# A change to a kernel

A Trainium2 kernel in raw Bass. Each change is traced through the code before it is run; then its result is given, and at the end why.

## The inputs

From the reference program:

~~~python
D_MODEL = 1024
BATCH = 1
SEQ = 256
DEPTH = 2
GRID_W = 64
CTX_LEN = 256
EPS = 1e-6
N_MOD = 6
HEAD_DIM = 64
N_Q_HEADS = 8
N_KV_HEADS = 2
Q_PER_KV = N_Q_HEADS // N_KV_HEADS
WINDOW = 128
ATTN_BLOCK = 128
BAND = 3 * ATTN_BLOCK
ROPE_BASE = 10000.0
FNET_GROUPS = 4
FNET_GROUP_DIM = 128
FNET_WIDTH = FNET_GROUPS * FNET_GROUP_DIM
HYENA_WIDTH = 512
HYENA_ORDER = 2
SHORT_CONV = 3
FILTER_EMB = 33
FILTER_BANDS = (FILTER_EMB - 1) // 2
FILTER_HIDDEN = 64
DECAY_TARGET = 1e-2
FAST_DECAY_PCT = 0.3
SLOW_DECAY_PCT = 1.5
ATTN_WIDTH = N_Q_HEADS * HEAD_DIM
KV_WIDTH = N_KV_HEADS * HEAD_DIM
N_BRANCHES = 3
Q_OFF = 0
K_OFF = Q_OFF + ATTN_WIDTH
V_OFF = K_OFF + KV_WIDTH
F_OFF = V_OFF + KV_WIDTH
H_OFF = F_OFF + FNET_WIDTH
G_OFF = H_OFF + (HYENA_ORDER + 1) * HYENA_WIDTH
IN_WIDTH = G_OFF + N_BRANCHES * D_MODEL
N_EXPERTS = 16
N_GROUPS = 4
EXPERTS_PER_GROUP = N_EXPERTS // N_GROUPS
TOP_K = 2
EXPERT_FF = 1024
EXPERT_BLOCK = 128
~~~

The reference program's inputs, by name, type and shape:

~~~text
x: float32 [1, 256, 1024]
c: float32 [1, 1024]
ctx: float32 [1, 256, 1024]
c_ctx: float32 [1024]
w_mod: float32 [2, 1024, 6144]
b_mod: float32 [2, 6144]
norm_mix: float32 [2, 1024]
norm_ffn: float32 [2, 1024]
w_in: float32 [2, 1024, 5888]
attn_sink: float32 [2, 8]
conv_w: float32 [2, 3, 1536]
conv_b: float32 [2, 1536]
filt_w1: float32 [2, 33, 64]
filt_b1: float32 [2, 64]
filt_freq: float32 [2, 64]
filt_w2: float32 [2, 64, 64]
filt_b2: float32 [2, 64]
filt_w3: float32 [2, 64, 2048]
hyena_bias: float32 [2, 2, 512]
w_branch_attn: float32 [2, 512, 1024]
w_branch_fnet: float32 [2, 512, 1024]
w_branch_hyena: float32 [2, 512, 1024]
w_out: float32 [2, 1024, 1024]
w_router: float32 [1024, 16]
b_router: float32 [16]
w_exp_gate: float32 [2, 16, 1024, 1024]
w_exp_up: float32 [2, 16, 1024, 1024]
w_exp_down: float32 [2, 16, 1024, 1024]
norm_final: float32 [1024]
~~~

## The kernel

This version passes the check below. Parts that the changes do not touch are left out, as marked.

~~~python
from contextlib import ExitStack
import concourse.bass as bass
from concourse import mybir
F32 = mybir.dt.float32
F32R = mybir.dt.float32r
I32 = mybir.dt.int32
ALU = mybir.AluOpType
ACT = mybir.ActivationFunctionType
AX = mybir.AxisListType
P = 128
D = 1024
KB = D // P
SEQ = 256
# ... lines 14 to 37 left out
C_ID, C_TRI, C_ONE = 0, 128, 256
C_DFT = 384
C_INV = C_DFT + 2 * 6 * P
# ... lines 41 to 54 left out
    T = tokens_of(l)
    out = [("row", 0), ("row", 1)]
    for tb in T:
# ... lines 58 to 66 left out
    T = tokens_of(l)
    S = list(range(len(T) // 2))
# ... lines 69 to 78 left out
        for tb in T:
            job("act", "in", l, c, tb)
        for tb in late_rows(l) if c == "x2" else ():
            for half in range(2):
                job("dve", "hT", l, 0, tb, half)
    for tb in T:
        job("act", "in", l, "q", tb)
    for tb in range(4):
        job("act", "in", l, "kv", tb)
    for tb in T:
        job("act", "in", l, "f", tb)
    for tb in range(4):
        job("act", "kT", l, tb)
    for tb in T:
# ... lines 93 to 116 left out
    for tb in T:
# ... lines 118 to 125 left out
    for tb in T:
        for half in range(2):
# ... lines 128 to 156 left out
def hybrid_kernel(nc, A, out):
# ... lines 158 to 167 left out
    DONE = {n: i + 1 for i, n in enumerate(order)}
# ... lines 169 to 192 left out
        for key, _, _ in mix[n_mix:until]:
# ... lines 194 to 203 left out
    with ctx:
        def sb(name, shape, dt=F32):
            return ctx.enter_context(nc.sbuf_tensor(name, shape, dt))
        def sem(name):
            return ctx.enter_context(nc.semaphore(name))
        bank = [ctx.enter_context(nc.psum_tensor(f"bank{i}", [P, 512], F32)) for i in range(8)]
# ... lines 210 to 214 left out
        hT = sb("hT", [P, KB, 512])
        work_at = -(-nc.sbuf_base // 32) * 32
        work = sb("work", [P, 8192])
# ... lines 218 to 220 left out
        ident = const[:, C_ID:C_ID + P]
        tri = const[:, C_TRI:C_TRI + P]
        ones = const[:, C_ONE:C_ONE + P]
        dft = const[:, C_DFT:C_INV].rearrange("p (t b m) -> p t b m", t=2, b=6)
# ... lines 225 to 232 left out
        hT_flat = hT[:, :, :].rearrange("p k n -> p (k n)")
# ... lines 234 to 250 left out
        decay = [t.rearrange("p (i n) -> p i n", i=2) for t in (mixed[:, 1024:2048], work[:, 6144:7168])]
        feats = [mixed[0:33, 2304:2560], work[0:33, 7168:7424]]
        w1 = [mixed[0:33, 2048:2112], work[0:33, 7424:7488]]
        w2 = [mixed[0:64, 2112:2240], work[0:64, 7488:7616]]
        rnorm = [mixed[:, 2560:3072], mixed[:, 5120:5632]]
        zero_i = mixed[:, 2240:2240 + ROWS_PER_PART].bitcast(I32)
        zeros = mixed[0:4, 5632:5632 + 3 * HY]
        scale_shift = work[:, 0:4096].rearrange("p (s j n) -> p s j n", s=2, j=2)
        A_bc, B_bc = scale_shift[:, :, 0, :], scale_shift[:, :, 1, :]
# ... lines 260 to 266 stand in the diff
        stage = work[:, 0:3072].rearrange("p (i j n) -> p i j n", i=2, j=3)
        Yspec = work[:, 0:4096].rearrange("p (s b n) -> p s b n", s=2, b=4)
        hy_tmp = work[:, 4096:5120].rearrange("p (i n) -> p i n", i=2)
        rope_tmp = work[:, 4096:5120].rearrange("p (i n) -> p i n", i=2)
        krow = work[:, 5120:5632].rearrange("p (t n) -> p t n", t=4)
        conv_w = [mixed[:, at:at + 2048].rearrange("p (j n) -> p j n", j=4) for at in (5120, 3072)]
        qrow = work[:, 6144:8192].rearrange("p (t n) -> p t n", t=4)
# ... lines 274 to 288 left out
        ys = work[:, 2048:4096].rearrange("p (i n) -> p i n", i=2)
        over_xT = work[:, 0:1024].rearrange("p (k n) -> p k n", k=KB)
# ... lines 291 to 299 left out
        unit_first = [ring[:, 3 * HALF:4 * HALF], work[:, 0:UNIT], work[:, UNIT:2 * UNIT], work[:, 2 * UNIT:3 * UNIT],
                      hT_flat[:, 0:UNIT], hT_flat[:, UNIT:2 * UNIT], ring[:, 4 * HALF:5 * HALF],
                      ring[:, 5 * HALF:6 * HALF]]
        unit_ride = [work[:, 6144:6144 + UNIT], work[:, 0:UNIT], work[:, UNIT:2 * UNIT]]
# ... lines 304 to 359 left out
        mm_done = sem("mm_done")
        act_took = sem("act_took")
# ... lines 362 to 373 left out
        rows_ready = sem("rows_ready")
        filt_loaded = [sem(f"filt_loaded{i}") for i in range(DEPTH)]
        taps_loaded = [sem(f"taps_loaded{i}") for i in range(DEPTH)]
        four_loaded = sem("four_loaded")
# ... lines 378 to 402 left out
        conv_done = sem("conv_done")
        spec_ready = sem("spec_ready")
# ... lines 405 to 440 left out
        T_BEFORE = [0, 4]
        SQUARES = [0, 4, 8, 12, 14]
        ROOTS = [0, 1, 5, 7, 9]
        ROWS_AT = {(0, 0): 0, (0, 1): 4, (1, 0): 8, (1, 1): 12}
# ... lines 445 to 500 left out
        def _(sp):
# ... lines 502 to 505 left out
            def conv_weights(l, c):
                if c == 2:
                    sp.wait_ge(conv_done, 3 * T_BEFORE[l] + len(tokens_of(l)))
                w, loaded = conv_w[c % 2], convw_loaded[c % 2]
                sp.dma_start(w[:, 0:3, :], A["conv_w"][l, :, c * HY:(c + 1) * HY].partition_broadcast(P)).then_inc(loaded, 16)
                sp.dma_start(w[:, 3, :], A["conv_b"][l, c * HY:(c + 1) * HY].partition_broadcast(P)).then_inc(loaded, 16)
            def conv_rows(l, c, s):
# ... lines 513 to 515 left out
                for tt in range(2):
                    if i >= 2:
                        sp.wait_ge(conv_done, i - 1)
                    if late_rows(l) and c == 0 and tt == 1:
                        sp.wait_ge(rows_ready, ROWS_AT[l, 0] + 4)
# ... lines 521 to 527 left out
            for u in range(KB):
# ... lines 529 to 533 left out
                if u == 3:
                    sp.dma_start(const[:, :], A["k_const"]).then_inc(const_loaded, 16)
            owner[3] = (unit_used, 1)
            n = 0
            for l in range(DEPTH):
                until = layer_start[l + 1] if l + 1 < DEPTH else len(mix)
                while n < until:
# ... lines 541 to 555 left out
                    if key[0] == "in":
                        seqs = range(len(tokens_of(l)) // 2)
                        if key[2] == "x1":
                            sp.wait_ge(mm_done, DONE[("hT", l, 0, 0, 0)])
# ... lines 560 to 579 left out
                def load(e, p):
                    i = position(e, p) % N_RAW
                    if isinstance(e, int) and e == 0 and p < N_RAW:
                        wait_place(i)
                        if i // 2 == 2:
                            sp.wait_ge(mm_done, DONE[("o", l, 1, tokens_of(l)[-1])])
# ... lines 586 to 624 left out
        def _(pool):
# ... lines 626 to 633 left out
            def bias_rows(g):
                l, part = GROUPS[g]
                bias, scale = group_stage(g)
                for j in range(4):
                    c = 4 * part + j
                    pool.dma_start(bias[32 * j:32 * (j + 1), :], A["b_mod"][l, c * CH:(c + 1) * CH].partition_broadcast(32))\
                        .then_inc(mod_bias_loaded, 16)
                    if j in SCALE_ROWS[part]:
                        norm_g = A["norm_ffn" if part else "norm_mix"][l, (c % 2) * CH:(c % 2 + 1) * CH]
# ... lines 643 to 656 left out
            pool.dma_start(x[:, 0:2, :], A["x"][0].rearrange("(t p) n -> p t n", p=P)).then_inc(x_loaded, 16)
            pool.dma_start(x[:, 2:4, :], A["ctx"][0].rearrange("(t p) n -> p t n", p=P)).then_inc(x_loaded, 16)
# ... lines 659 to 664 left out
            for r in (0, SEQ + 1):
# ... lines 666 to 676 left out
                    pool.dma_start(spec_dram[l, :, o * 5 * HY:(o + 1) * 5 * HY],
                                   made_spectra[l][:, o, :, :].rearrange("p b n -> p (b n)")).then_inc(spec_stored[o], 16)
            store_spectra(0)
# ... lines 680 to 687 stand in the diff
                u0, u1 = UNITS_BEFORE[l + 1], UNITS_BEFORE[l + 2]
                pool.wait_ge(mm_done, DONE[("qT", l, T[-1])])
                load_unit(l, u0)
                pool.wait_ge(mm_done, DONE[("fy", l, len(T) // 2 - 1, 3)])
                pool.dma_start(hy_bias, A["hyena_bias"][l].partition_broadcast(P)).then_inc(bias_loaded, 16)
                pool.wait_ge(mm_done, DONE[("pv", l, T[-1], NH // NKV - 1)])
                bias_rows(u0 // KB)
                pool.wait_ge(y_ready, 2 * (T_BEFORE[l] + len(T)))
                pool.wait_ge(mm_done, DONE[("c", l, 1, len(T) // 2 - 1, 1)])
# ... lines 697 to 707 left out
                pool.wait_ge(mm_done, DONE[("g", l, 2, 1, T[-1])])
                x_src = A["x"][0] if l == 0 else x_dram
                pool.dma_start(x[:, 0:2, :], x_src.rearrange("(t p) n -> p t n", p=P)).then_inc(x_loaded, 16)
                if len(T) > 2:
                    pool.dma_start(x[:, 2:4, :], A["ctx"][0].rearrange("(t p) n -> p t n", p=P)).then_inc(x_loaded, 16)
# ... lines 713 to 717 left out
                for k, tb in enumerate(T):
# ... lines 719 to 721 left out
                    pool.wait_ge(rows_ready, ROWS_AT[l, 1] + k + 1)
                    pool.dma_start(h2_of[l][tb * P:(tb + 1) * P, :], h2row[k]).then_inc(h2_stored[k % 2], 16)
                for b in range(2):
                    pool.wait_ge(h2_stored[b], 16 * (T_BEFORE[l] + len(T)) // 2)
# ... lines 726 to 733 left out
                pool.wait_ge(scattered, 16 * 2 * (T_BEFORE[l] + len(T)))
# ... lines 735 to 810 left out
            pool.dma_start(final_w, A["norm_final"].partition_broadcast(P)).then_inc(final_loaded, 16)
            pool.wait_ge(final_loaded, 16)
        @block.scalar
        def _(act):
            took = [0]
            def take(name):
                assert taker[name] == "act" and TAKEN[name] == took[0] + 1, name
                took[0] += 1
                act.wait_ge(mm_done, DONE[name])
                return bank[(DONE[name] - 1) % N_BANK]
            act.dma_start(c_raw[:, 0, :], A["c"].rearrange("o (p k) -> p (o k)", p=P)).then_inc(c_loaded, 16)
            act.dma_start(c_raw[:, 1, :], A["c_ctx"].rearrange("(p k) -> p k", p=P)).then_inc(c_loaded, 16)
            act.dma_start(frow_id, A["k_const"][0:3 * DEPTH, C_ID:C_ID + 3 * DEPTH]).then_inc(fcol_loaded, 16)
            for i, name in enumerate(("filt_b1", "filt_freq", "filt_b2")):
                for half in range(2):
                    act.dma_start(frows[DEPTH * i:DEPTH * (i + 1), half, :], A[name]).then_inc(fcol_loaded, 16)
# ... lines 827 to 843 left out
            def split_high(key):
                c = SPLIT_NO[key]
                s, v = slot_at[key]
                for q in range(4):
# ... lines 848 to 853 left out
                    else:
                        if q < 3:
                            act.wait_ge(split_used, 3 * (c - 1) + q + 1)
                        else:
                            act.wait_ge(mm_done, DONE[SPLIT[c - 1][1]])
# ... lines 859 to 861 left out
            def high_parts(l, tb, half, name, out_sem):
                act.wait_ge(mm_done, DONE[name])
# ... lines 864 to 882 left out
            def filter_step(l, g):
# ... lines 884 to 887 left out
                if g in (2, 3):
                    o = g - 2
                    for sign in (1, 0):
                        for tt in range(2):
                            act.wait_ge(dve_took, TAKEN[("f3", l, o, sign, tt)])
# ... lines 893 to 903 left out
            for l in range(DEPTH):
                T = tokens_of(l)
                Lb = NE * l
                if l:
                    squares(2 * l, range(2), lambda k: act.wait_ge(combined, T_BEFORE[l - 1] + k + 1))
# ... lines 909 to 916 left out
                def late_square(tb):
                    act.wait_ge(combined, T_BEFORE[l - 1] + tb + 1)
# ... lines 919 to 923 left out
                for c, name in enumerate(("v", "x1", "x2")):
                    ahead = split_high(("in", l, ("x1", "x2", "q")[c]))
                    begin, end = (len(T) - 1, len(T)) if c == 0 else (0, len(T) // 2)
# ... lines 927 to 975 left out
                act.wait_ge(conv_done, 3 * T_BEFORE[l] + 2 * len(T))
# ... lines 977 to 988 left out
                for s in range(len(T) // 2):
                    for g in range(5):
                        if g < 4:
                            b = take(("fp", l, s, g))
                            nc.scalar.activation(pq[:, g % 2, :], b[:, :], ACT.Copy).then_inc(act_took, 1)
                        if g > 0:
                            b = take(("fy", l, s, g - 1))
                            nc.scalar.activation(yfT[:, g - 1, s * SEQ:(s + 1) * SEQ], b[:, 0:SEQ], ACT.Copy)\
                                .then_inc(act_took, 1)
                pairs = head_pairs(l)
                pb = NH // NKV * T_BEFORE[l]
                for i in range(len(pairs) + 2):
                    if i < len(pairs):
# ... lines 1002 to 1018 left out
                for br in range(3):
                    for n in range(2):
# ... lines 1021 to 1029 left out
                        if n == 0:
                            w = len(T) * P
                            if br:
                                act.wait_ge(mm_done, DONE[("b", l, br - 1, 1, T[-1])])
# ... lines 1034 to 1058 left out
                def high(e, p):
                    pos = position(e, p)
                    i = pos % N_RAW
                    if isinstance(e, int):
                        n = ready_at(e, p) - 1
                        act.wait_ge(slot_loaded[i], 16 * (loaded[i] + n // N_RAW + 1))
                    else:
                        act.wait_ge(slot_loaded[i], e * 32 + 16 * (loaded[i] + (p - 4 - i) // N_RAW + 1))
                    if isinstance(e, int) and ready_at(e, p) <= N_SPLIT:
                        act.wait_ge(dve_took, TAKEN[("o", l, 1, T[-1])])
                    else:
# ... lines 1070 to 1082 stand in the diff
                        nc.scalar.activation(xsT_hi[:, par, 4 * half:4 * half + 4, :],
                                             bank[2 + half][:, :].rearrange("p (k n) -> p k n", k=4), ACT.Copy)\
                            .then_inc(xt_hi, 1)
                def gate(e):
                    act.wait_ge(w_used, ready_at(e, 3) + Wb)
                    if isinstance(e, int) and e == 0:
                        for b in range(2):
                            act.wait_ge(h2_stored[b], 16 * (T_BEFORE[l] + len(T)) // 2)
                    if not (isinstance(e, int) and e + Lb == 0):
                        act.wait_ge(h_done, e * 2 + 2 * Lb)
                    for n in range(2):
                        nc.scalar.activation(silu[:, n, :], bank[2 + 2 * n][:, :], ACT.Silu).then_inc(silu_done, 1)
                def expert(e, par):
                    for p in range(turns(e)):
                        if p + 2 < turns(e):
                            high(e, p + 2)
# ... lines 1099 to 1102 left out
                        if p == min(9, turns(e) - 1):
                            for half in range(2):
                                act.wait_ge(ht_mm, e * 2 + (2 * Lb + half + 1))
                                nc.scalar.activation(hexpT_hi[:, par, 4 * half:4 * half + 4, :],
                                                     bank[6 + half][:, :].rearrange("p (k n) -> p k n", k=4), ACT.Copy)\
# ... lines 1108 to 1110 left out
                def high_next(e, p):
                    if isinstance(e, int) and e == NE - 1:
                        high(NE, 8 + p)
                    else:
                        high(e + 1, p)
# ... lines 1116 to 1154 left out
            squares(4, range(2), lambda k: act.wait_ge(combined, T_BEFORE[1] + k + 1))
            root(4, 0, 2)
        @block.vector
        def _(dve):
# ... lines 1159 to 1164 left out
            def take(name):
                assert taker[name] == "dve" and TAKEN[name] == took[0] + 1, name
                took[0] += 1
                dve.wait_ge(mm_done, DONE[name])
# ... lines 1169 to 1204 left out
            def taps(l, o):
                pm = filt_pm[l][o]
                dve.wait_ge(taps_loaded[l], 48)
                for sign in (1, 0):
                    for tt in range(2):
                        b = take(("f3", l, o, sign, tt))
                        TT(pm[:, sign, tt, :], b[:, :], decay[l][:, tt, :], ALU.mult).then_inc(dve_took, 1)
                        yield
                sizes = filt_abs[l][o]
                for tt in range(2):
                    dve.wait_ge(diff_abs, 8 * l + 4 * o + 2 + tt + 1)
                    TT(sizes[1][:, tt, :], sizes[0][:, tt, :], sizes[1][:, tt, :], ALU.max).then_inc(abs_ready, 1)
# ... lines 1217 to 1276 left out
            def modulated(row, k, tb):
                link(nc.vector.scalar_tensor_tensor(out=row, in0=x[:, tb, :], scalar=stat[:, 3, k:k + 1],
                                                    in1=A_bc[:, tb // 2, :], op0=ALU.mult, op1=ALU.mult))
                TT(row, row, B_bc[:, tb // 2, :], ALU.add).then_inc(rows_ready, 1)
            def first_norm(l):
# ... lines 1282 to 1286 left out
                for tb in T:
                    if tb >= 2:
                        dve.wait_ge(mm_done, DONE[("hT", l, 0, tb - 2, 1)])
# ... lines 1290 to 1296 left out
            def late_norm(l, low):
                inverse_rms(2 * l, 2, 2, 1)
                for tb in late_rows(l):
                    next(low)
                    dve.wait_ge(mm_done, DONE[("hT", l, 0, tb - 2, 1)])
                    modulated(hrow[:, tb % 2, :], tb, tb)
            def combine(l, k, tb):
# ... lines 1304 to 1306 left out
                dve.wait_ge(scaled, T_BEFORE[l] + k + 1)
# ... lines 1308 to 1312 left out
                dve.wait_ge(combined, T_BEFORE[l] + k + 1)
# ... lines 1314 to 1332 left out
            for l in range(DEPTH):
                T = tokens_of(l)
                nt = len(T)
                def convolve(c):
                    i = 3 * T_BEFORE[l] + c * nt
                    dve.wait_ge(convw_loaded[c % 2], 32 * ((2 * l + c // 2 if c % 2 == 0 else l) + 1))
                    for tb in T:
# ... lines 1340 to 1345 left out
                        TT(zt, zt, conv_w[c % 2][:, 3, :], ALU.add).then_inc(conv_done, 1)
                        i += 1
                        dve.wait_ge(conv_done, i)
# ... lines 1349 to 1369 left out
                low = split_low(("in", l, "x1"))
                if late_rows(l):
# ... lines 1372 to 1375 left out
                    low = split_low(("in", l, "x2"))
                    late_norm(l, low)
                    steps_of(low, 2)
                    low = split_low(("in", l, "q"))
# ... lines 1380 to 1384 left out
                    low = split_low(("in", l, "kv"))
# ... lines 1386 to 1389 left out
                    low = split_low(("in", l, "f"))
# ... lines 1391 to 1397 left out
                else:
# ... lines 1399 to 1402 left out
                    low = split_low(("in", l, "x2"))
# ... lines 1404 to 1408 left out
                    for c, name in ((1, "q"), (2, "kv")):
                        conv = convolve(c)
                        low = split_low(("in", l, name))
# ... lines 1412 to 1422 left out
                dve.wait_ge(mm_done, DONE[("fy", l, nt // 2 - 1, 3)])
# ... lines 1424 to 1427 left out
                def row_sums(i):
                    dve.wait_ge(exp_done, 2 * (pb + i + 1))
                    link(nc.vector.reciprocal(inv_row[:, i % 4, :], row_sum[:, i % 4, :]))
                    if i >= 2:
                        dve.wait_ge(mm_done, DONE[("pt", l, *pairs[i - 2], 1)])
                    TT(inv_sum[:, i % 2, :, :], ident.unsqueeze(1).broadcast_to([P, NKV, P]),
                       inv_row[:, i % 4, :].unsqueeze(2).broadcast_to([P, NKV, P]), ALU.mult).then_inc(sum_ready, 1)
                for i in range(len(pairs) + 3):
                    if i < len(pairs):
                        tb, j = pairs[i]
                        nk = 512 if tb < 2 else 256
                        if i >= 3:
                            dve.wait_ge(mm_done, DONE[("pt", l, *pairs[i - 3], 1)])
# ... lines 1441 to 1463 left out
                for o in range(2):
                    for s in range(nt // 2):
                        for half in range(2):
# ... lines 1467 to 1469 left out
                            if half == 0 and o:
                                dve.wait_ge(mm_done, DONE[("c", l, 0, s, 1)])
# ... lines 1472 to 1480 left out
                            TT(yi, yi, hy_tmp[:, 1, :], ALU.add).then_inc(spec_ready, 1)
                            dve.wait_ge(spec_ready, 2 * (o * (nt // 2) + s) + half + 1 + 2 * T_BEFORE[l])
                    for s in range(nt // 2):
                        for tt in range(2):
# ... lines 1485 to 1488 left out
                            TT(hy_tmp[:, tt, :], b[:, :], hy_tmp[:, tt, :], ALU.add).then_inc(dve_took, 1)
                            dve.wait_ge(dve_took, took[0])
                            TT(y, hy_tmp[:, tt, :], z[:, tb, 1 + o, :], ALU.mult).then_inc(y_ready, 1)
                        dve.wait_ge(y_ready, 2 * T_BEFORE[l] + o * nt + 2 * (s + 1))
                for br in range(3):
# ... lines 1494 to 1507 left out
                    low = split_low(("g", l, br + 1, 0) if br < 2 else ("o", l, 0))
                    for n in range(2):
# ... lines 1510 to 1514 left out
                        for tb in T:
# ... lines 1516 to 1531 left out
                            else:
                                ins.then_inc(merged_ready, 1)
                                dve.wait_ge(merged_ready, 2 * T_BEFORE[l] + n * nt + T.index(tb) + 1)
                low = split_low(("o", l, 1))
                for tb in T:
                    for half in range(2):
                        low_parts(l, tb, half, ("mT", l, tb, half), mT_lo, mT_high, 2 * T_BEFORE[l] + 2 * tb + half + 1)
                    for _ in range(4 // nt):
                        next(low)
# ... lines 1541 to 1565 left out
                def low(e, p):
                    pos = position(e, p)
                    dve.wait_ge(hi_done, ready_at(e, p) + Wb)
# ... lines 1569 to 1575 stand in the diff
                    w44 = wins.rearrange("p (q j i) -> p q j i", j=4, i=4)
                    ups = rt4[:, 1:5, :].rearrange("p a b -> p (a b)")[:, 0:4 * k].rearrange("p (q i) -> p q i", i=4)
                    downs = rt[:, 14, 0:4 * k].rearrange("p (q i) -> p q i", i=4)
# ... lines 1579 to 1601 left out
                b = take(("cnt", l))
# ... lines 1603 to 1622 left out
                link(nc.vector.tensor_reduce(rt1[:, 2, 0:nt], r16(12), AX.X, ALU.max))
                link(nc.vector.tensor_reduce(rt1[:, 3, 0:nt], r16(12), AX.X, ALU.add))
                link(TT(rt1[:, 3, 0:nt], rt1[:, 3, 0:nt], rt1[:, 2, 0:nt], ALU.subtract))
# ... lines 1626 to 1631 stand in the diff
                nc.vector.tensor_reduce(most[:, :], b[:, 0:NE], AX.X, ALU.max).then_inc(dve_took, 1)
                def shares():
                    link(TT(r(10), r(0), r(9), ALU.mult))
# ... lines 1635 to 1654 left out
                def low_next(e, p):
                    if isinstance(e, int) and e == NE - 1:
                        low(NE, 8 + p)
                    else:
                        low(e + 1, p)
                def take_ys(e, par):
# ... lines 1661 to 1663 left out
                    for n in range(2):
                        nc.vector.tensor_copy(ys[:, par, n * CH:(n + 1) * CH], bank[n][:, :]).then_inc(ys_took, 1)
                def hidden(e):
# ... lines 1667 to 1670 left out
                    for n in range(2):
                        TT(hexp[:, n, :], bank[3 + 2 * n][:, :], silu[:, n, :], ALU.mult).then_inc(h_done, 1)
# ... lines 1673 to 1716 left out
                with dve.If(busiest > P):
                    dve.wait_ge(ys_stored[0], 8 * (Lb + NE))
                    with dve.Fori(0, OVER_BLOCKS[l] * NE) as k:
                        dve.wait_ge(o["s"], k + 1)
                        for n in range(2):
                            t = TT(hexp[:, n, :], bank[3 + 2 * n][:, :], silu[:, n, :], ALU.mult)
                        t.then_inc(o["h"], 1)
                        dve.wait_ge(o["d"], k + 1)
                        for n in range(2):
                            t = nc.vector.tensor_copy(ys[:, 0, n * CH:(n + 1) * CH], bank[n][:, :])
                        t.then_inc(o["ys"], 1)
                if l + 1 < DEPTH:
                    low = split_low(("in", l + 1, "v"))
                    hidden_layer(l + 1, 1, lambda: next(low))
                    made = taps(l + 1, 0)
                    for _ in low:
# ... lines 1733 to 1751 left out
        def _(pe):
            at = [0]
            def begin(*name):
                i = at[0]
                assert order[i] == name, (order[i], name)
                if i >= N_BANK:
                    old = order[i - N_BANK]
                    pe.wait_ge(act_took if taker[old] == "act" else dve_took, TAKEN[old])
                at[0] += 1
# ... lines 1761 to 1766 stand in the diff
                return ins
            unit = [0]
            def modulation():
# ... lines 1770 to 1778 left out
                for j in range(4):
                    ins = nc.tensor.matmul(bank[MOD_BANK][32 * j:32 * (j + 1), :],
# ... lines 1781 to 1786 left out
            def taps(l, o):
                pe.wait_ge(hid_ready, l + 1)
                pe.wait_ge(taps_loaded[l], 48)
                for sign in (1, 0):
                    for tt in range(2):
                        b = begin("f3", l, o, sign, tt)
                        mm(b[:, :], hid[l][:, 3 - sign, tt * P:(tt + 1) * P], w3[l][:, o, :], True, True).then_inc(mm_done, 1)
            def tap_norm(l, o):
                pe.wait_ge(abs_ready, 4 * l + 2 * o + 2)
                b = begin("fn", l, o)
                for tt in range(2):
                    ins = mm(b[:, :], ones, filt_abs[l][o][1][:, tt, :], tt == 0, tt == 1)
                ins.then_inc(mm_done, 1)
            def tap_spectra(l, o):
                for k, (blk, sign) in enumerate(((FR0, 0), (FR1, 0), (FIZ, 1), (FI1, 1), (FRN, 0))):
                    b = begin("fk", l, o, k)
                    for tt in range(2):
                        ins = mm(b[:, :], dft[:, tt, blk, :], filt_pm[l][o][:, sign, tt, :], tt == 0, tt == 1)
                    ins.then_inc(mm_done, 1)
            def filter_step(l, g):
                if g == 0:
                    pe.wait_ge(filt_loaded[l], 64)
                    b = begin("fl", l, 1)
                    if l:
                        b = bank[EARLY_BANK]
                    mm(b[0:64, 0:SEQ], w1[l], feats[l], True, True).then_inc(mm_done, 1)
                elif g == 1:
                    pe.wait_ge(sin_out, 2 * l + 1)
                    b = begin("fl", l, 2)
                    mm(b[:, 0:SEQ], w2[l], hid[l][0:64, 2, :], True, True).then_inc(mm_done, 1)
# ... lines 1817 to 1825 left out
            b = begin("fc")
            mm(b[:, 0:3 * DEPTH], frows.rearrange("p h n -> p (h n)"), frow_id, True, True).then_inc(mm_done, 1)
# ... lines 1828 to 1831 left out
                    filter_step(*what)
            pe.wait_ge(small_loaded, N_SMALL)
            for l in range(DEPTH):
# ... lines 1835 to 1844 stand in the diff
                    cols, n = quarter(key, q)
                    c = n // 2
                    for k in range(2):
# ... lines 1848 to 1851 left out
                        mm(b[:, 0:c], th, wh, kk == 0, False)
                        mm(b[:, 0:c], th, wl, False, False)
                        ins = mm(b[:, 0:c], tl, wh, False, kk == KB - 1)
# ... lines 1855 to 1858 left out
                def project(key, names, tbs, lo=hT_lo, ready=None):
                    n0 = 4 * SPLIT_NO[key]
                    if ready is None:
                        banks = [begin(*n) for n in names]
                        for q in range(4):
                            pe.wait_ge(split_lo, n0 + q + 1)
                            for b, tb in zip(banks, tbs):
                                part_products(b, lo, tb, key, q, tb == tbs[-1])
                            if key[0] == "g":
# ... lines 1868 to 1875 stand in the diff
                for kind, tb in first_chunk(l):
                    if kind == "row":
                        turn_row(0, tb, tb, hrow[:, tb % 2, :])
                    else:
                        project(("in", l, "v"), [("in", l, "v", tb)], [tb], ready=lambda tb: ("hT", l, 0, tb, 1))
                for c in ("x1", "x2", "q", "kv", "f"):
                    tbs = range(4) if c == "kv" else T
                    if c == "kv":
                        pe.wait_ge(dve_took, TAKEN[("hT", l, 0, 3, 1)])
# ... lines 1885 to 1888 left out
                for tb in range(4):
# ... lines 1890 to 1893 left out
                    b = begin("kT", l, tb)
                    turn(b, krow[:, tb, :], 1).then_inc(mm_done, 1)
                for tb in T:
                    if tb < 2:
                        pe.wait_ge(turned, 4 * l + tb + 1)
                    else:
                        pe.wait_ge(act_took, TAKEN[("in", l, "q", tb)])
                    b = begin("qT", l, tb)
                    turn(b, qrow[:, tb, :], 4).then_inc(mm_done, 1)
                pe.wait_ge(four_loaded, 16 * (l + 1))
                pe.wait_ge(act_took, TAKEN[("in", l, "f", T[-1])])
                for s in range(nt // 2):
                    for g in range(5):
                        if g < 4:
                            b = begin("fp", l, s, g)
                            for tt in range(2):
                                ins = mm(b[:, :], frow[:, 2 * s + tt, g * P:(g + 1) * P],
                                         four[:, tt * 512:(tt + 1) * 512], tt == 0, tt == 1)
                            ins.then_inc(mm_done, 1)
                        if g > 0:
                            pe.wait_ge(act_took, TAKEN[("fp", l, s, g - 1)])
                            b = begin("fy", l, s, g - 1)
                            for j in range(2):
                                ins = mm(b[:, 0:SEQ], four[:, 1024 + j * P:1024 + (j + 1) * P],
                                         pq[:, (g - 1) % 2, j * SEQ:(j + 1) * SEQ], j == 0, j == 1)
                            ins.then_inc(mm_done, 1)
                pairs = head_pairs(l)
                pb = NH // NKV * T_BEFORE[l]
                pe.wait_ge(act_took, TAKEN[("qT", l, T[-1])])
                for i in range(len(pairs) + 3):
                    if i < len(pairs):
                        tb, j = pairs[i]
                        keys = slice(0, 512) if tb < 2 else slice(256, 512)
                        both = [begin("sc", l, tb, j, g) for g in range(NKV)]
                        for g, b in enumerate(both):
                            rows = slice(g * HD, (g + 1) * HD)
                            mm(b[:, 0:keys.stop - keys.start], qT[rows, j ^ g, tb * P:(tb + 1) * P], kT[rows, keys],
                               True, True).then_inc(mm_done, 1)
                    if 2 <= i < len(pairs) + 2:
                        tb, j = pairs[i - 2]
                        pe.wait_ge(sum_ready, pb + i - 1)
                        for g in range(NKV):
                            b = begin("pt", l, tb, j, g)
                            for k in range(4 if tb < 2 else 2):
                                ins = mm(b[:, k * P:(k + 1) * P], P_buf[:, (i - 2) % 3, g, k * P:(k + 1) * P],
                                         inv_sum[:, i % 2, g, :], True, True)
                            ins.then_inc(mm_done, 1)
                    if i >= 3:
# ... lines 1942 to 1944 left out
                        b = begin("pv", l, tb, j)
# ... lines 1946 to 1952 left out
                pe.wait_ge(conv_done, 3 * (T_BEFORE[l] + nt))
                for o in range(2):
                    for s in range(nt // 2):
                        if o:
                            pe.wait_ge(y_ready, 2 * T_BEFORE[l] + 2 * (s + 1))
                        for blk in (FR0, FI0, FR1, FI1):
                            b = begin("u", l, o, s, blk)
                            for tt in range(2):
# ... lines 1961 to 1969 stand in the diff
                for k, tb in enumerate(T):
                    pe.wait_ge(y_ready, 2 * T_BEFORE[l] + nt + k + 1)
                    b = begin("yhT", l, tb)
                    turn(b, z[:, tb, 0, :], 4).then_inc(mm_done, 1)
                pe.wait_ge(act_took, TAKEN[("yhT", l, T[-1])])
                for br in range(3):
# ... lines 1976 to 1978 left out
                    for n in range(2):
                        banks = [begin("b", l, br, n, tb) for tb in T]
                        for q in range(4):
# ... lines 1982 to 1985 left out
                            for b, tb in zip(banks, T):
                                th, tl = (t[:, q, tb * P:(tb + 1) * P] for t in (branch_hi, branch_lo[br]))
                                mm(b[:, :], th, wh, q == 0, False)
                                mm(b[:, :], th, wl, False, False)
                                ins = mm(b[:, :], tl, wh, False, q == 3)
# ... lines 1991 to 1995 left out
                for k, tb in enumerate(T):
                    pe.wait_ge(merged_ready, 2 * T_BEFORE[l] + nt + k + 1)
                    for half in range(2):
# ... lines 1999 to 2006 stand in the diff
                for k in range(nt + 2):
                    if k < nt:
                        tb = T[k]
                        pe.wait_ge(dve_took, TAKEN[("mT", l, tb, 1)])
                        for n in range(2):
                            b = begin("o", l, n, tb)
# ... lines 2013 to 2016 left out
                        logits(T[k - 2])
                    if 1 <= k <= nt:
# ... lines 2019 to 2026 stand in the diff
                    ins = mm(b[:, k * NE:w16], ones if k else tri, sel[:, 0:w16 - k * NE], k == 0, k == nt - 1)
                ins.then_inc(mm_done, 1)
                b = begin("tot", l)
                for k in range(nt):
                    ins = mm(b[:, 0:NE], ones, sel[:, k * NE:(k + 1) * NE], k == 0, k == nt - 1)
                ins.then_inc(mm_done, 1)
                for i in (2, 3):
                    old = [n for n in order[:DONE[("tot", l)]] if (DONE[n] - 1) % N_BANK == i][-1]
# ... lines 2035 to 2037 left out
                def turn_xs(e, par):
# ... lines 2039 to 2041 left out
                        pe.wait_ge(xs_loaded[par], (e - par) * 8 + 16 * ((NE // 2 - 1 + par) * l + par))
                    pe.wait_ge(h_done, e * 2 + 2 * Lb)
# ... lines 2044 to 2049 stand in the diff
                            pe.wait_ge(placed, 2 * l + 2)
                            for k in range(nt):
                                ins = mm(bank[MOD_BANK][:, 0:1], place[1][:, k, :], tok_no[:, k:k + 1], k == 0, k == nt - 1)
                            ins.then_inc(second_mm, 1)
                        for j in range(4):
                            for k in range(nt):
                                rows = h2row[k][:, half * 512:(half + 1) * 512]
                                s4 = rows.rearrange("p (q i k) -> p q k i", q=2, k=2)
                                ins = mm(bank[2 + half][:, j * P:(j + 1) * P], s4[:, j // 2, j % 2, :], place[0][:, k, :],
                                         k == 0, k == nt - 1)
                        ins.then_inc(xt_mm, 1)
                def turn_rows_of(dst, src):
                    s4 = src.rearrange("p (q i k) -> p q k i", q=2, k=2)
                    for j in range(4):
                        ins = nc.tensor.transpose(dst[:, j * P:(j + 1) * P], s4[:, j // 2, j % 2, :], ident)
                    return ins
                def product(bk, hi, lo, e, p, par):
                    pe.wait_ge(lo_done, ready_at(e, p) + Wb)
                    i = position(e, p) % N_SPLIT
                    for k in range(2):
                        kk = 2 * (p % 4) + k
                        first = p % 4 == 0 and k == 0
                        for n in range(2):
                            cols = slice(k * D + n * CH, k * D + (n + 1) * CH)
                            mm(bk[n][:, :], hi[:, par, kk, :], w_hi[:, i, cols], first, False)
                            mm(bk[n][:, :], hi[:, par, kk, :], w_lo[:, i, cols], False, False)
                        for n in range(2):
                            cols = slice(k * D + n * CH, k * D + (n + 1) * CH)
                            ins = mm(bk[n][:, :], lo[:, par, kk, :], w_hi[:, i, cols], False, p % 4 == 3 and k == 1)
                    ins.then_inc(w_used, 1)
                def gate_up(e, par):
                    pe.wait_ge(xt_lo, e * 2 + (2 * Lb + 2))
                    for p in range(8):
                        up = p // 4
                        product((bank[2 + up], bank[4 + up]), xsT_hi, xsT_lo, e, p, par)
                def down(e, par, part):
# ... lines 2086 to 2088 left out
                    for p in (8 + 2 * part, 9 + 2 * part):
                        product((bank[0], bank[1]), hexpT_hi, hexpT_lo, e + 1, p, par)
                def turn_h(e):
                    for half in range(2):
# ... lines 2093 to 2095 left out
                        turn_rows_of(bank[6 + half], hexp[:, half, :]).then_inc(ht_mm, 1)
# ... lines 2097 to 2150 left out
def _constants():
# ... lines 2152 to 2163 left out
    dft = np.zeros((256, 6, 128))
# ... lines 2165 to 2180 left out
    for half, pos in ((0, t // 64), (1, t % 64)):
# ... lines 2182 to 2194 left out
    four = np.zeros((128, 1280))
# ... lines 2196 to 2199 left out
    tt = pos / f32(255)
# ... lines 2201 to 2230 left out
~~~

## The check

Each version is built for the chip and then run in the instruction-level simulator with its race detector on. The run must end, and the outputs must be finite and agree with the reference within bounds. A version can fail by a data race, a semaphore race, a deadlock, NaN or inf, wrong values, a read of memory that it has not written, or a refusal by the build. The simulator fills memory that was never written with NaN and refuses most reads of bytes that still belong to an earlier tile.

## Change 1, to the kernel above

~~~diff
--- before.py
+++ after.py
@@ -260,7 +260,7 @@
         G_bc = work[:, 4096:6144].rearrange("p (s n) -> p s n", s=2)
         hrow = work[:, 6144:8192].rearrange("p (i n) -> p i n", i=2)
         h2row = [hrow[:, 0, :], hrow[:, 1, :], mixed[:, 4096:5120], mixed[:, 5120:6144]]
-        four = work[:, 0:1280]
+        four = work[:, 6144:7424]
         P_buf = work[:, 0:3120].rearrange("p (i g n) -> p i g n", i=3, g=2)
         PT = work[:, 3120:5168].rearrange("p (i g k n) -> p i g k n", i=2, g=2, k=4)
         inv_sum = work[:, 5632:6144].rearrange("p (i g n) -> p i g n", i=2, g=2)
@@ -680,8 +680,9 @@
             for l in range(DEPTH):
                 T = tokens_of(l)
                 Lb = NE * l
+                pool.wait_ge(mm_done, DONE[("hT", l, 0, T[-1], 1)])
+                pool.dma_start(four, A["k_four"]).then_inc(four_loaded, 16)
                 pool.wait_ge(conv_done, 3 * (T_BEFORE[l] + len(T)))
-                pool.dma_start(four, A["k_four"]).then_inc(four_loaded, 16)
                 for o in range(2):
                     pool.wait_ge(spec_stored[o], 16 * (l + 1))
                 pool.dma_start(spectra.rearrange("p o b n -> p (o b n)"), spec_dram[l]).then_inc(spec_loaded, 16)
@@ -1070,13 +1071,13 @@
                         act.wait_ge(w_used, ready_at(e, p) + (Wb - N_SPLIT))
                     nc.scalar.activation(w_hi[:, pos % N_SPLIT, :], raw(i), ACT.Copy).then_inc(hi_done, 1)
                 nc.scalar.activation(c_raw[:, 1, l:l + 1], c_raw[:, 1, l:l + 1], ACT.Sigmoid)
+                high(0, 0)
                 logits(l, T[-2])
-                high(0, 0)
-                high(0, 1)
                 transposed(l, T[-1])
                 logits(l, T[-1])
                 act.wait_ge(act_took, TAKEN[("r", l, T[-1])])
                 nc.scalar.activation(rt[:, 0, 0:len(T) * NE], rt[:, 0, 0:len(T) * NE], ACT.Sigmoid).then_inc(aff_ready, 1)
+                high(0, 1)
                 def take_xs(e, par):
                     for half in range(2):
                         act.wait_ge(xt_mm, e * 2 + (2 * Lb + half + 1))
@@ -1569,7 +1570,6 @@
                     TT(w_lo[:, pos % N_SPLIT, :], raw(pos % N_RAW), w_hi[:, pos % N_SPLIT, :].bitcast(F32),
                        ALU.subtract).then_inc(lo_done, 1)
                 low(0, 0)
-                low(0, 1)
                 dve.wait_ge(aff_ready, l + 1)
                 def ranked(val, k, at, best, out):
                     wins = rt[:, at:at + 4, :].rearrange("p a b -> p (a b)")[:, 0:16 * k]
@@ -1626,6 +1626,7 @@
                 for i2 in range(2):
                     nc.vector.tensor_scalar(idx_tok[:, i2, 0:nt], rt1[:, 2 + i2, 0:nt], -1.0, None, ALU.add)\
                         .then_inc(idx_ready, 1)
+                low(0, 1)
                 dve.wait_ge(second_mm, l + 1)
                 nc.vector.tensor_copy(idx_over[:, 0:1], bank[MOD_BANK][:, 0:1]).then_inc(second_idx, 1)
                 b = take(("tot", l))
@@ -1761,6 +1762,9 @@
                 return bank[i % N_BANK]
             def mm(o, a, b, first, last):
                 return nc.tensor.matmul(o, a, b, start=first, stop=last)
+            def keep_busy(b, n):
+                for _ in range(n):
+                    mm(b[:, 0:2 * P], ident, dft[:, 0, 0:2, :].rearrange("p b m -> p (b m)"), True, True)
             def turn(dst, src, n):
                 for j in range(n):
                     ins = nc.tensor.transpose(dst[:, j * P:(j + 1) * P], src[:, j * P:(j + 1) * P], ident)
@@ -1835,10 +1839,16 @@
                 T = tokens_of(l)
                 nt = len(T)
                 Lb = NE * l
+                def fill_of(p, k):
+                    if p == 0 and k == 0:
+                        return 14 if l else 8
+                    return int(p == 1 and k == nt - 1)
                 def turn_row(p, k, tb, row):
-                    pe.wait_ge(rows_ready, ROWS_AT[l, p] + k + 1)
                     for half in range(2):
                         b = begin("hT", l, p, tb, half)
+                        if half == 0:
+                            keep_busy(b, fill_of(p, k))
+                            pe.wait_ge(rows_ready, ROWS_AT[l, p] + k + 1)
                         turn(b, row[:, half * 512:(half + 1) * 512], 4).then_inc(mm_done, 1)
                 def part_products(b, lo, tb, key, q, last):
                     hi = high_of(key, q)
@@ -1868,8 +1878,10 @@
                                 ride(l, key[2], "g", 4 * key[3] + q)
                         return
                     for name, tb in zip(names, tbs):
+                        b = begin(*name)
+                        if l == 0 and tb == 0:
+                            keep_busy(b, 7)
                         pe.wait_ge(dve_took, TAKEN[ready(tb)])
-                        b = begin(*name)
                         for q in range(4):
                             pe.wait_ge(split_lo, n0 + q + 1)
                             part_products(b, lo, tb, key, q, tb == T[-1])
@@ -1961,9 +1973,11 @@
                                 ins = mm(b[:, :], dft[:, tt, blk, :], z[:, 2 * s + tt, 0, :], tt == 0, tt == 1)
                             ins.then_inc(mm_done, 1)
                     for s in range(nt // 2):
-                        pe.wait_ge(spec_ready, 2 * T_BEFORE[l] + 2 * (o * (nt // 2) + s + 1))
                         for tt in range(2):
                             b = begin("c", l, o, s, tt)
+                            if tt == 0:
+                                keep_busy(b, 8 if nt == 2 else 0)
+                                pe.wait_ge(spec_ready, 2 * T_BEFORE[l] + 2 * (o * (nt // 2) + s + 1))
                             for k in range(4):
                                 ins = mm(b[:, :], inv[:, k, tt * P:(tt + 1) * P], Yspec[:, s, k, :], k == 0, k == 3)
                             ins.then_inc(mm_done, 1)
@@ -1999,8 +2013,10 @@
                         b = begin("mT", l, tb, half)
                         turn(b, merged[:, tb, half * 512:(half + 1) * 512], 4).then_inc(mm_done, 1)
                 def logits(tb):
+                    b = begin("r", l, tb)
+                    if tb in T[-2:]:
+                        keep_busy(b, 2 if tb == T[-1] else 3 if l == 0 else 6)
                     pe.wait_ge(act_took, TAKEN[("hT", l, 1, tb, 1)])
-                    b = begin("r", l, tb)
                     for k in range(KB):
                         ins = mm(b[:, 0:NE], hT[:, k, tb * P:(tb + 1) * P], wr[:, k, :], k == 0, k == KB - 1)
                     ins.then_inc(mm_done, 1)
@@ -2019,8 +2035,9 @@
                         turn_row(1, k - 1, T[k - 1], h2row[k - 1])
                 b = begin("slots", l)
                 mm(b[:, 0:P], ones, tri, True, True).then_inc(mm_done, 1)
+                b = begin("cnt", l)
+                keep_busy(b, 12 if nt == 4 else 10)
                 pe.wait_ge(sel_ready, l + 1)
-                b = begin("cnt", l)
                 sel = rt[:, 9, :]
                 w16 = nt * NE
                 for k in range(nt):
@@ -2044,6 +2061,7 @@
                     for half in range(2):
                         turn_rows_of(bank[2 + half], xs[:, par, half * 512:(half + 1) * 512]).then_inc(xt_mm, 1)
                 def place_first():
+                    keep_busy(bank[2], 1)
                     pe.wait_ge(placed, 2 * l + 1)
                     for half in range(2):
                         if half:
~~~

### Trace

1. The diff, in order.
 - `four` moves from `work[:, 0:1280]` to `work[:, 6144:7424]`.
 - Pool: the `A["k_four"]` load, with `four_loaded`, now follows a wait on `DONE[("hT", l, 0, T[-1], 1)]` and precedes the `conv_done` wait.
 - ACT: `high(0, 0)` moves before `logits(l, T[-2])`; `high(0, 1)` moves after `aff_ready`. Touches `w_hi`, `hi_done`.
 - DVE: `low(0, 1)` moves after the `idx_ready` increments. Touches `w_lo`, `lo_done`.
 - PE: new `keep_busy(b, n)`, matmuls of `ident` with 256 columns of `dft` into `b[:, 0:256]`.
 - PE `turn_row`: `begin` before `rows_ready`, fill of 8 or 14 at `p == 0, k == 0` and 1 at the last row of `p == 1`.
 - PE `project`, `ready` form: `begin` before the `dve_took` wait, fill of 7 for layer 0, `tb` 0.
 - PE "c": `begin` before `spec_ready`, fill of 8 when `nt == 2`.
 - PE `logits`: `begin` before the `act_took` wait, fill of 2, 3 or 6.
 - PE "cnt": `begin` before `sel_ready`, fill of 12 or 10.
 - PE `place_first`: one fill into `bank[2]` before `placed`.

2. Columns of `work` at the new place. `four` covers 6144 to 7423. `hrow` covers 6144:8192, with row 0 at 6144:7168 and row 1 at 7168:8192. `qrow = work[:, 6144:8192]` viewed as `(t n)` with `t=4` gives rows of 512: row 0 at 6144:6656, row 1 at 6656:7168, row 2 at 7168:7680 and row 3 at 7680:8192. So `four` lies over all of `qrow` rows 0 and 1 and over 256 columns of row 2. For layer 1 also stand there `decay[1]` at 6144:7168 and `feats[1]` at 7168:7424. `unit_ride[0]` begins at 6144 too. Each neighbour needs its time compared with that of `four`.

3. Does the load overwrite an `hrow` row still to be read? In layer 0, `T` has four entries and `hrow[:, tb % 2, :]` is used twice. DVE waits for `("hT", l, 0, tb - 2, 1)` before reuse. The load waits for `DONE[("hT", 0, 0, 3, 1)]`, the second half of row 3. PE matmuls and transposes complete in program order, and `mm_done` is attached to the last transpose, so all four rows have been read. In layer 1 the wait is on row 1, the last of two. The `hrow` suspicion closes at that wait.

4. Is `qrow` dead when the load is issued? The loop `for c in ("x1", "x2", "q", "kv", "f")` on PE comes after the first chunk, which holds the `hT` turns and "v". The projection "q" therefore follows `("hT", l, 0, T[-1], 1)` in the order, and the q rows are made after the load's only guard. PE reads them at
 `turn(b, qrow[:, tb, :], 4).then_inc(mm_done, 1)`,
 after `turned >= 4 * l + tb + 1` for `tb < 2`, or after `act_took >= TAKEN[("in", l, "q", tb)]` for the rest. Only after every qT turn does PE execute `pe.wait_ge(four_loaded, 16 * (l + 1))`.

5. Trip through layer 0.
 - Pool passes `hT` row 3 and issues the DMA into 6144:7424. The next printed Pool line waits for `conv_done`, not for `four_loaded`.
 - The q rows are put at 6144:6656, 6656:7168, 7168:7680 and 7680:8192.
 - PE turns `qrow[0]`. Nothing that PE has waited for includes the completion of the DMA.
 - PE then waits for `four_loaded >= 16` and reads `four[:, 0:512]`, that is 6144:6656.
 In layer 1, with `T` of two rows, q rows 0 and 1 occupy 6144:7168 and the wait is for 32. The same happens.

6. Could any printed wait put the DMA before the q rows are written? The wait on `four_loaded` stands on PE alone, after qT. The writers of q are released by `mm_done` of ("in", l, "q", tb), and PE gets there without that semaphore. The bodies that write `qrow` on ACT and DVE are left out, so a wait there cannot be seen. It would not repair the contents, however: the DMA would then come first and the q rows would lie over the table. The opposite order, with q finished and turned before the DMA, would need Pool to wait for qT before the load. Its wait on `("qT", l, T[-1])` comes only later. The Trainium skill says that a DMA's data has landed only once the full count of 16 has arrived, so issuing it early is no proof.

7. Consequence for the table. If the DMA lands first, columns 6144:7168 hold q rows when `fp` reads `four[:, 0:1024]`. Those are precisely the 1024 columns used for `tt` 0 and 1. In layer 0, q row 2 also covers 7168:7424, which is `four[:, 1024:1280]`, the part that `fy` reads. Every Fourier product would be wrong. If the DMA lands late, after q is written and before it is turned, q is corrupted instead. Each of these two orders damages a result, and on the printed lines the accesses are unordered.

8. A second collision, with `unit_ride`. Pool waits for `("qT", l, T[-1])` and then runs `load_unit(l, u0)`. Its guard fits a destination at `qrow`, such as `unit_ride[0]` at 6144, and `fp` and `fy` read `four` after qT. The body of `load_unit` is left out, so the destination is not shown. If it is `unit_ride[0]`, that load also runs unordered against the reads of `four`. This stays a possibility and is not needed for the finding.

9. `decay[1]` and `feats[1]`: layer 0's end uses them through `taps(l + 1, 0)` and `filter_step`. Their loads and last uses are partly left out, so this neighbour decides nothing.

10. `keep_busy`. The operands are `ident` (128 columns) and 256 contiguous columns of `dft`, both in SBUF, and the output is 256 fp32 columns of one bank. Does the fill hit a bank not yet taken? In `turn_row`, "hT", "r", "cnt" and "c" each call `begin` first, which waits for the taker of the bank's previous use. Each fill uses `start=True`, and the real group also begins with `start` or a transpose, so no filler sum is added. Both run on PE in order, and `mm_done` is not incremented by fillers. In `place_first` the fill uses `bank[2]`; the preceding loop `for i in (2, 3)` looks up the last old use of that bank, but its wait is left out. The real products write the same bank right afterwards.

11. Waits exchanged with `begin`. PE still needs both conditions before going on, and the order list is unchanged: "slots", then "cnt". The `dve_took` or `act_took` value needed by `begin` belongs to an entry eight places earlier, already required before. No new cycle comes from that exchange.

12. `high` and `low`. `high(0, 0)` waits for `TAKEN[("o", l, 1, T[-1])]`. On PE the "o" of `T[-1]` is issued at `k = nt - 1`, before `logits(T[nt - 2])` at `k = nt`, so the earlier wait does not depend on that logit. `low(0, 1)` needs `hi_done` from `high(0, 1)`, which follows `aff_ready`; DVE passes `aff_ready` before the ranking. `lo_done` still rises in the order 0, 1, and PE's `product` waits for it. No cycle appears.

13. Weighing. The fill matmuls and reorderings close on the printed lines. The moved `four` does not: the DMA write into 6144:7424 is unordered with PE's qT reads of `qrow`, and PE waits for `four_loaded` only after them. The writes of q over the same columns are not ordered with it by any printed line either. The race detector should report this in layer 0 before any output is compared; wrong values would be the result if some hidden wait ordered the load first. The forecast is a data race on the shared columns of `four` and `qrow`.

Verdict before the run: it fails with a data race (chance of passing: 3 in 100).

### Result

The version failed with a data race.

~~~text
RaceCondition: Single-core race (core 0)
WRITE(work) without proper synchronization with prior op WRITE(work) that updates four_loaded to 16, but this WRITE only waited on four_loaded >= 0. The prior op is SDMA packets on SWDGE queue 0 (qPoolDynamic) engines 0,1,2,3,4,5,6,7,8,9,10,11,12,13,14,15 (#24 on engine 0).
Prior Instruction I-773 :  PL DMACopy wait:S[mm_done]>=33 out=[dt.float32@work_set+6144:[[8192, 128], [1, 1280]]] in=[dt.float32@in_k_four_dram_set:[[1280, 128], [1, 1280]]] queue=qPoolDynamic mode=Copy oob_is_err=True cce_op=AluOpType.bypass single_packet=False ant_dge_precooked=False  update:S[four_loaded]+=16
Current Instruction I-1619 : ACT Activation wait:S[mm_done]>=44 out=[dt.float32@work_set+6144:[[8192, 128], [1, 512]]] in=[dt.float32@bank1_set:[[512, 128], [1, 512]], 0, 1, 0] func=ActivationFunctionType.Copy  update:S[act_took]++1
~~~

## Trying a fix

Steps 4 and 5 found this: I-773 is the Pool load of `four` after `mm_done` 33, I-1619 the ACT copy into 6144:6656 after `mm_done` 44. The repair must put the load after the last qT turn. Step 8's likely `unit_ride[0]` collision needs `load_unit` held until `four` is read.

~~~diff
--- before.py
+++ after.py
@@ -681,5 +681,5 @@
                 T = tokens_of(l)
                 Lb = NE * l
-                pool.wait_ge(mm_done, DONE[("hT", l, 0, T[-1], 1)])
+                pool.wait_ge(mm_done, DONE[("qT", l, T[-1])])
                 pool.dma_start(four, A["k_four"]).then_inc(four_loaded, 16)
                 pool.wait_ge(conv_done, 3 * (T_BEFORE[l] + len(T)))
@@ -688,7 +688,6 @@
                 pool.dma_start(spectra.rearrange("p o b n -> p (o b n)"), spec_dram[l]).then_inc(spec_loaded, 16)
                 u0, u1 = UNITS_BEFORE[l + 1], UNITS_BEFORE[l + 2]
-                pool.wait_ge(mm_done, DONE[("qT", l, T[-1])])
+                pool.wait_ge(mm_done, DONE[("fy", l, len(T) // 2 - 1, 3)])
                 load_unit(l, u0)
-                pool.wait_ge(mm_done, DONE[("fy", l, len(T) // 2 - 1, 3)])
                 pool.dma_start(hy_bias, A["hyena_bias"][l].partition_broadcast(P)).then_inc(bias_loaded, 16)
                 pool.wait_ge(mm_done, DONE[("pv", l, T[-1], NH // NKV - 1)])
~~~

The last qT turn ends every read of `qrow`, and PE waits for `four_loaded` before its first read of `four`. The last fy then orders the unit load behind that table. PE's printed lines from qT to fy consume no unit, so no cycle shows. The risks are a hidden tenant of columns 6144:7424, a hidden wait that needs the spectra or the unit sooner, and a fault in the fills that the race hid. The old unit load's guard makes the place likely free. Chance of passing: 75 in 100.

The patched version failed with a data race.

~~~text
RaceCondition: Single-core race (core 0)
WRITE(mixed) without proper synchronization with prior op READ(mixed) which is DVE instruction #1051, but this WRITE is only synchronized with DVE instructions through #1050.
Prior Instruction I-5460 : DVE TensorTensor wait:S[stage_loaded1]>=432 out=[dt.float32@work_set+1536:[[8192, 128], [1, 1536]]] in=[dt.float32@work_set+1536:[[8192, 128], [1, 1536]], dt.float32@mixed_set+5120:[[7168, 128], [1, 1536]]] op=AluOpType.mult  update:S[dve_step]++1
Current Instruction I-2716 : ACT Activation wait:S[mm_done]>=319 out=[dt.float32@mixed_set+5120:[[7168, 128], [1, 256]]] in=[dt.float32@bank3_set:[[512, 128], [1, 256]], 0, 1, 0] func=ActivationFunctionType.Copy  update:S[act_took]++1
~~~

### A second try, on top of the first

The first fault is gone from the report; the first patch fell short, because the moved load had carried a second order. I-5460, a DVE product, reads `conv_w[0]` at `mixed` 5120:6656. I-2716, an ACT copy of 256 columns, writes 5120:5376; its width fits `yfT` in the fy step. If each row adds 48, `stage_loaded1` 432 is the ninth row there, layer 1's last c == 2 row. ACT's printed wait is only `3 * T_BEFORE[l] + 2 * len(T)`, while all rows need nt more. Before the change, Pool's `conv_done` wait preceded the `four` load, and `four_loaded` passed that order through PE's fp and fy to ACT. Moving the load broke this. ACT needs the full wait itself. Before the fp and fy loop it covers `pq`, `yfT` and later `P_buf` writes, and keeps the load early.

~~~diff
--- before.py
+++ after.py
@@ -987,4 +987,5 @@
                     nc.scalar.activation(qT[:, :, tb * P:(tb + 1) * P], b[:, :].rearrange("p (j n) -> p j n", j=4),
                                          ACT.Copy).then_inc(act_took, 1)
+                act.wait_ge(conv_done, 3 * (T_BEFORE[l] + len(T)))
                 for s in range(len(T) // 2):
                     for g in range(5):
~~~

The target is 18 in layer 1 and 12 in layer 0, the counts Pool and PE already use, so ACT cannot write `yfT` before the last convolution row has read its weights. DVE's printed convolution needs nothing from the fp or fy copies, so no cycle is expected. The remaining risk is a left-out reader that relied on PE's first fp products following `conv_done`, or a fault in the fills or moved splits that the races hid. Chance of passing: 74 in 100.

The patched version passed the check.

The pass confirms that nothing raced or deadlocked in the simulator (not run on a chip), and the patch cures both faults by real order. The table load now starts only after the last qT turn, still ahead of the `conv_done` wait, and the unit load gives up its overlap with the Fourier products. The first try's "must" holds only while `four` stays on the columns of `qrow`; a place clear of `qrow` would also remove the first fault. The ACT wait also holds the first `pq` copies. That columns 6144:7424 are free and that the unit load lands there were guesses at left-out lines. The place of `yfT` is left out too, so naming I-2716 as the fy copy rests on its width; the pass bears out only that ACT lacked the order after the last convolution row.

## Why change 1 failed

The rule for the first fault comes from the Trainium skill's page "DMA: Bandwidth & Descriptors": a DMA's data has landed only at the full semaphore count, so `mm_done` does not order its write. The original kept `four` at 0:1280, clear of `qrow`, and loaded it after `conv_done`.

The second fault needs its own rule: a wait also protects whatever is reached through the semaphores behind it. Once the load stood ahead of the `conv_done` wait, `four_loaded` no longer told PE, and through PE's products ACT, that the last convolution row had read its weights. The new columns of `four` play no part in that. A wait on `conv_done` ahead of the load, on PE ahead of its first fp products, or on ACT itself supplies the order.

A chip would be harmed: if the load lands first, q overwrites the table before `fp` reads it; if it lands late but before q is turned, it overwrites q.

The trace in hindsight. The forecast was right; steps 4 to 6 decided it, and the first message confirms the write against write that steps 6 and 13 named beside the qT reads.

The trace missed a second fault, which the second run showed: hoisting the load above the `conv_done` wait cut ACT's order after the last convolution row. Step 1 lists the hoist, but no step asks what that wait gave to others. Step 13's summing up, that only the moved `four` stays open, is therefore too narrow.

Step 3 is false: "In layer 1 the wait is on row 1, the last of two". `ROWS_AT` gives (1, 0) four rows (8 to 12), and PE waits for `TAKEN[("hT", l, 0, 3, 1)]`. Rows 2 and 3 reuse `hrow`, so the layer 1 load could hit row 2 and the first 256 columns of row 3. Step 4 shares the slip where it says that the first chunk "holds the `hT` turns": the job list puts those of `late_rows(l)` after "x2", though still before "q". No run showed this third fault; the patched version lacks it, since its load waits for the last qT turn.

Step 11 is false: "an entry eight places earlier". The distance is `N_BANK`, and `mm_done>=44` with `bank1` rules out 8, since 43 mod 8 is 3.

Step 8's `unit_ride` doubt rests on left-out lines and stays unsettled: the patched version moves that unit load behind `fy`, and no run kept it at its old place beside the new guard. Steps 9 and 10 lean on left-out lines too.

To carry over. When a DMA load is hoisted and its buffer moved within a shared arena, list every view over the new columns and check that each earlier use of them ends before the load is issued and that each later write comes after the table's last read, in every layer and for every row that uses them. Then list what the wait that the load used to follow had ordered for other engines through the load's semaphore, and give that order again to each engine that still needs it.
